# A change to a kernel

A Trainium2 kernel in Tile. Each change is traced through the code before it is run; then its result is given, and at the end why.

## The inputs

From the reference program:

~~~python
D_MODEL = 1024
BATCH = 1
SEQ = 256
DEPTH = 2
N_HEADS = 16
HEAD_DIM = 64
ATTN_DIM = N_HEADS * HEAD_DIM
ROT_DIM = HEAD_DIM // 4
ROPE_THETA = 500000.0
D_FF = 2816
FFN_RESIDUAL_WEIGHT = 0.5
N_A_LAYERS = DEPTH // 2
N_B_LAYERS = DEPTH - N_A_LAYERS
DILATION_PAIRS = ((128, 1), (512, 4), (2048, 16))
MOBA_BLOCK = 256
MOBA_TOPK = 3
MOBA_Q_CHUNK = 32
RMS_EPS = 1e-6
kernel_name = 'hybrid_dilated_moba_yoco'
_drawn_inputs = setup_inputs
def setup_inputs(seed: int = 0) -> dict:
    key = jax.random.key(seed)
    ks = jax.random.split(key, 18)
    f32 = jnp.float32
    def w(k, shape, fan_in):
        return jax.random.normal(k, shape, f32) * (fan_in ** -0.5)
    def gain(k, shape):
        return 1.0 + 0.02 * jax.random.normal(k, shape, f32)
    return {
        'x': jax.random.normal(ks[0], (BATCH, SEQ, D_MODEL), f32),
        'ffn1_norm': gain(ks[1], (DEPTH, D_MODEL)),
        'ffn1_w_gate': w(ks[2], (DEPTH, D_MODEL, D_FF), D_MODEL),
        'ffn1_w_up': w(ks[3], (DEPTH, D_MODEL, D_FF), D_MODEL),
        'ffn1_w_down': w(ks[4], (DEPTH, D_FF, D_MODEL), D_FF),
        'mix_norm': gain(ks[5], (DEPTH, D_MODEL)),
        'ffn2_norm': gain(ks[6], (DEPTH, D_MODEL)),
        'ffn2_w_gate': w(ks[7], (DEPTH, D_MODEL, D_FF), D_MODEL),
        'ffn2_w_up': w(ks[8], (DEPTH, D_MODEL, D_FF), D_MODEL),
        'ffn2_w_down': w(ks[9], (DEPTH, D_FF, D_MODEL), D_FF),
        'a_w_qkv': w(ks[10], (N_A_LAYERS, D_MODEL, 3 * ATTN_DIM), D_MODEL),
        'a_w_o': w(ks[11], (N_A_LAYERS, ATTN_DIM, D_MODEL), ATTN_DIM),
        'kv_norm': gain(ks[12], (D_MODEL,)),
        'kv_w': w(ks[13], (D_MODEL, 2 * ATTN_DIM), D_MODEL),
        'b_w_q': w(ks[14], (N_B_LAYERS, D_MODEL, ATTN_DIM), D_MODEL),
        'b_w_o': w(ks[15], (N_B_LAYERS, ATTN_DIM, D_MODEL), ATTN_DIM),
        'final_norm': gain(ks[16], (D_MODEL,)),
    }
def setup_inputs(seed=0):
    import zlib
    import numpy as np
    out = dict(_drawn_inputs(seed))
    spreads = {}
    factors = {'ffn1_norm': 4.464,
     'mix_norm': 6.527,
     'ffn2_norm': 5.076,
     'kv_norm': 8.0,
     'final_norm': 2.859}
    for name, (base, spread) in spreads.items():
        noise = np.random.default_rng([zlib.crc32(name.encode()), seed]).standard_normal(out[name].shape)
        drawn = base * np.exp(spread * noise) if base else spread * noise
        out[name] = __import__('jax').numpy.asarray(drawn.astype(out[name].dtype))
    for name, factor in factors.items():
        out[name] = (out[name] * factor).astype(out[name].dtype)
    return out
~~~

## The kernel

This version passes the check below.

~~~python
from contextlib import ExitStack
import numpy as np
import concourse.bass as bass
import concourse.tile as tile
from concourse import mybir
from concourse.masks import make_identity
from concourse._compat import with_exitstack
F32 = mybir.dt.float32
F32R = mybir.dt.float32r
AF = mybir.ActivationFunctionType
ALU = mybir.AluOpType
P = 128
S = 256
NT = S // P
D = 1024
KD = D // P
F = 2816
KF = F // P
H = 16
DH = 64
HG = 4
NG = H // HG
ROT = 16
HALF = ROT // 2
LEAD = 4
SEVEN = {"f11": {1: 1, 3: 3, 5: 5, 7: 7}}
for f in ("f10", "f20", "f21"):
    SEVEN[f] = {0: 1, 1: 2, 3: 4, 5: 6, 7: 10}
EPS = 1e-6
SCALE = DH ** -0.5
BIG = 1e30
GAINS = [("ffn1_norm", 0), ("mix_norm", 0), ("ffn2_norm", 0), ("kv_norm", None),
         ("ffn1_norm", 1), ("mix_norm", 1), ("ffn2_norm", 1)]
def shape_constants():
    inv = np.float32(500000.0) ** (-np.arange(HALF, dtype=np.float32) / np.float32(HALF))
    ang = np.arange(S, dtype=np.float32)[:, None] * inv.astype(np.float32)[None, :]
    cos, sin = np.cos(ang).astype(np.float32), np.sin(ang).astype(np.float32)
    rot = np.zeros((NT, P, 2, ROT), np.float32)
    for t in range(NT):
        c, s = cos[t * P:(t + 1) * P], sin[t * P:(t + 1) * P]
        rot[t, :, 0] = np.concatenate([c, c], axis=1)
        rot[t, :, 1] = np.concatenate([-s, s], axis=1)
    diff = np.arange(S)[:, None] - np.arange(S)[None, :]
    causal = diff >= 0
    count = np.zeros((S, S), np.float32)
    for window, dil in ((128, 1), (512, 4), (2048, 16)):
        count += causal & (diff <= window) & (diff % dil == 0)
    masks = np.zeros((2, P, 3 * P), np.float32)
    for i, c in enumerate((count, causal.astype(np.float32))):
        with np.errstate(divide="ignore"):
            m = np.where(c > 0, np.log(np.maximum(c, 1)) / SCALE, -BIG).astype(np.float32)
        masks[i, :, :P] = m[:P, :P]
        masks[i, :, P:] = m[P:]
    return rot, masks
@with_exitstack
def trunk(ctx: ExitStack, tc: tile.TileContext, a: dict, out: bass.AP):
    nc = tc.nc
    PS = bass.MemoryType.PSUM
    const = ctx.enter_context(tc.tile_pool(name="const", bufs=1))
    rawp = ctx.enter_context(tc.tile_pool(name="rawp", bufs=4))
    wp = ctx.enter_context(tc.tile_pool(name="wp", bufs=8))
    xp = ctx.enter_context(tc.tile_pool(name="xp", bufs=1))
    ap_ = ctx.enter_context(tc.tile_pool(name="ap", bufs=22))
    ep = ctx.enter_context(tc.tile_pool(name="ep", bufs=5))
    pp = ctx.enter_context(tc.tile_pool(name="pp", bufs=2))
    sp = ctx.enter_context(tc.tile_pool(name="sp", bufs=4))
    accp = ctx.enter_context(tc.tile_pool(name="accp", bufs=5, space=PS))
    trp = ctx.enter_context(tc.tile_pool(name="trp", bufs=3, space=PS))
    def atile(shape, dt=F32, name="a"):
        return ap_.tile(shape, dt, tag="a", name=name)
    def acc(name):
        return accp.tile([P, 512], F32, tag="acc", name=name)
    def flat(ap):
        return ap.rearrange("p c n -> p (c n)")
    def parts_of(hi, lo, src, scale=1.0, later=None):
        def rest():
            if isinstance(scale, float):
                return nc.vector.tensor_sub(lo, src, hi.bitcast(F32))
            return nc.vector.scalar_tensor_tensor(lo, src, scale, hi.bitcast(F32), op0=ALU.mult, op1=ALU.subtract)
        first = nc.scalar.activation(hi, src, AF.Copy, scale=scale)
        (later or (lambda call: call()))(rest)
        return first
    def etile(name, dt=F32):
        return ep.tile([P, S], dt, tag="e", name=name)
    def trt(name):
        return trp.tile([P, 512], F32, tag="tr", name=name)
    h = const.tile([P, NT, D], F32, name="h")
    gT = const.tile([P, len(GAINS) * KD], F32, name="gT")
    nc.scalar.dma_start(gT, a["gains"])
    BF16 = mybir.dt.bfloat16
    fill = const.tile([P, 512], BF16, name="fill")
    nc.vector.memset(fill, 1.0)
    busy = trt("busy")
    for i in range(8):
        nc.tensor.matmul(busy, fill[:, :P], fill, start=True, stop=True)
    ones = const.tile([P, P], F32, name="ones")
    nc.vector.memset(ones, 1.0)
    expo = const.tile([P, 1], F32, name="expo")
    nc.vector.memset(expo, -0.5)
    def table(func, after):
        scrap = sp.tile([P, 1], F32, tag="scrap", name="scrap")
        nc.scalar.activation(scrap, after, func, scale=0.0)
    table(AF.Silu, expo)
    ident = const.tile([P, P], F32, name="ident")
    make_identity(nc, ident)
    rot = const.tile([P, NT, 2, ROT], F32, name="rot")
    masks = const.tile([P, 2, 3 * P], F32, name="masks")
    def late_constants():
        nc.sync.dma_start(rot, a["rot"].rearrange("t p c n -> p t c n"))
        nc.sync.dma_start(masks, a["masks"].rearrange("i p n -> p i n"))
    def unit(name, k, n, srcs):
        raw = rawp.tile([P, k, n], F32, tag="raw", name=f"raw_{name}")
        for dst, src in srcs:
            nc.sync.dma_start(raw if dst is None else raw[:, :, dst], src)
        return pieces_of(name, raw, k, n)
    def pieces_of(name, raw, k, n):
        pieces = []
        for j in range(0, k, 1024 // n):
            kk = min(1024 // n, k - j)
            wh = wp.tile([P, kk, n], F32R, tag="wh", name=f"wh_{name}_{j}")
            wl = wp.tile([P, kk, n], F32R, tag="wl", name=f"wl_{name}_{j}")
            r = raw[:, j:j + kk, :]
            nc.scalar.activation(wh, r, AF.Copy)
            nc.vector.tensor_sub(wl, r, wh.bitcast(F32))
            for i in range(kk):
                pieces.append((wh[:, i, :], wl[:, i, :]))
        return pieces
    def rows(w, k0, k, c0, n):
        return w[k0 * P:(k0 + k) * P, c0:c0 + n].rearrange("(k p) n -> p k n", p=P)
    def product(accs, xh, xl, ws, first, last):
        for ac, (wh, wl) in zip(accs, ws):
            nc.tensor.matmul(ac, xh, wh, start=first(ac) if callable(first) else first, stop=False)
        for ac, (wh, wl) in zip(accs, ws):
            nc.tensor.matmul(ac, xh, wl, start=False, stop=False)
        for ac, (wh, wl) in zip(accs, ws):
            nc.tensor.matmul(ac, xl, wh, start=False, stop=last)
    def products_t(acs, wss, xs, first, last):
        for ac, ws in zip(acs, wss):
            for i, ((wh, wl), x) in enumerate(zip(ws, xs)):
                nc.tensor.matmul(ac, wh, flat(x), start=first and i == 0, stop=False)
        for ac, ws in zip(acs, wss):
            for i, ((wh, wl), x) in enumerate(zip(ws, xs)):
                nc.tensor.matmul(ac[:, :S], wl, x[:, 0, :], start=False, stop=last and i == len(ws) - 1)
    pairs = {}
    def gain(k, gi, name, src, tag="x"):
        if k % 2 == 0:
            pairs[tag] = xp.tile([P, 2, 2, S], F32R, tag=f"{tag}{k // 2}", name=f"x_{name}_{k}")
        x = pairs[tag][:, k % 2]
        g = gT[:, gi * KD + k:gi * KD + k + 1]
        parts_of(x[:, 0, :], x[:, 1, :], src, g)
        return x
    class Rows:
        def __init__(self, xs):
            self.xs = xs
        def __getitem__(self, t):
            return [tuple(x[:, i, t * P:(t + 1) * P] for i in range(2)) for x in self.xs]
    class Norm:
        def __init__(self, gi, name, also=None):
            self.gi, self.name, self.also = gi, name, also
            self.x, self.x2, self.col, self.row, self.late = [], [], None, None, []
        def scale(self, k, src):
            self.x.append(gain(k, self.gi, self.name, src))
        def finish(self):
            v = sp.tile([P, NT], F32, tag="var", name=f"v_{self.name}")
            nc.vector.scalar_tensor_tensor(v, self.sums[:, :, 0], EPS, self.sums[:, :, 1], op0=ALU.add, op1=ALU.add)
            r = sp.tile([P, NT], F32, tag="rms", name=f"c_{self.name}")
            nc.gpsimd.tensor_tensor(r, v, expo.to_broadcast([P, NT]), op=ALU.pow)
            half = sp.tile([P, NT], F32, tag="half", name=f"half_{self.name}")
            nc.vector.tensor_scalar_mul(half, r, 0.5)
            self.col = [r[:, t:t + 1] for t in range(NT)]
            self.half = [half[:, t:t + 1] for t in range(NT)]
        def spread(self, bank=trt):
            ps = bank(f"row_{self.name}")[:, :S]
            for t in range(NT):
                diag = ep.tile([P, P], F32, tag="e", name=f"diag_{self.name}_{t}")
                nc.vector.tensor_scalar_mul(diag, ident, self.col[t])
                nc.tensor.matmul(ps[:, t * P:(t + 1) * P], ones, diag, start=True, stop=True)
            self.row = sp.tile([P, S], F32, tag="row", name=f"r_{self.name}", bufs=1)
            nc.vector.tensor_copy(self.row, ps)
        def part(self, t, c):
            if not c and not t:
                self.sums = sp.tile([P, NT, 2], F32, tag="sums", name=f"sums_{self.name}")
            junk = atile([P, 512], name=f"sq_{self.name}_{t}{c}")
            nc.scalar.activation(junk, h[:, t, c * 512:(c + 1) * 512], AF.Square, scale=D ** -0.5,
                                 accum_out=self.sums[:, t, c:c + 1])
        def turn(self, c):
            trs = []
            for j in range(2):
                tr = trt(f"x_{self.name}_{c}{j}")
                for i in range(2):
                    k = 4 * c + 2 * j + i
                    for t in range(NT):
                        nc.tensor.transpose(tr[:, (2 * i + t) * P:(2 * i + t + 1) * P], h[:, t, k * P:(k + 1) * P], ident)
                    src = tr[:, i * S:(i + 1) * S]
                    self.scale(k, src)
                    if self.also is not None:
                        self.x2.append(gain(k, self.also, f"{self.name}2", src, "kx"))
        def last(self):
            if self.late is not None:
                self.turn(1)
                self.late = None
                self.finish()
        def done(self, t, c):
            self.part(t, c)
            if (t, c) == (0, 1):
                self.turn(0)
    class Agenda:
        def __init__(self):
            self.now, self.calls = 0.0, []
            self.hot, self.behind = (), {}
        def mark(self, ins):
            self.behind[ins.ins.engine] = ins.ins.name
            return ins
        def queue(self, ins):
            name = self.behind.get(ins.ins.engine)
            if name is not None:
                tc.add_manual_dep(ins.ins, name, mybir.DependencyInfo(mybir.DependencyClass.NoSync, mybir.DependencyReason.DATA))
        def clear(self, ahead=1.4):
            for at, call, _ in self.calls:
                if call in self.hot and at <= self.now + ahead:
                    return at - self.now + 0.01
            return 0.0
        def after(self, wait, call, *args):
            self.calls.append((self.now + wait, call, args))
            self.calls.sort(key=lambda c: c[0])
        def soon(self, call):
            self.after(0.7, call)
        def freed(self, rest):
            self.after(0.7, lambda: self.mark(rest()))
        def run_next(self):
            at, call, args = self.calls.pop(0)
            self.now = max(self.now, at)
            call(*args)
        def run(self, steps):
            for cost in steps:
                if cost is None:
                    self.run_next()
                    continue
                self.now += cost
                while self.calls and self.calls[0][0] <= self.now:
                    self.run_next()
    class Pieces:
        def __init__(self, specs, agenda):
            self.specs, self.raws, self.parts, self.rest = specs, [], [], []
            self.agenda, self.asked = agenda, 0
        def load(self, u):
            while len(self.raws) <= min(u, len(self.specs) - 1):
                name, k, n, srcs = self.specs[len(self.raws)]
                raw = rawp.tile([P, k, n], F32, tag="raw", name=f"raw_{name}")
                for dst, src in srcs:
                    nc.sync.dma_start(raw if dst is None else raw[:, :, dst], src)
                self.raws.append(raw)
        def split(self, i):
            end = 2 * len(self.specs)
            while self.asked <= min(i, end - 1):
                m = self.asked
                self.load(m // 2 + 2)
                self.asked += 1
                self.agenda.after(self.agenda.clear(), self.emit, m)
        def emit(self, i):
            end = 2 * len(self.specs)
            while len(self.parts) <= i:
                m = len(self.parts)
                u, j = divmod(m, 2)
                self.load(u + 2)
                name, k, n, _ = self.specs[u]
                k //= 2
                raw = self.raws[u][:, j * k:j * k + k]
                wh, wl = [wp.tile([P, k, n], F32R, tag=tag, name=f"{tag}_{name}_{j}") for tag in ("wh", "wl")]
                self.agenda.queue(nc.scalar.activation(wh, raw, AF.Copy))
                self.parts.append([(wh[:, r, :], wl[:, r, :]) for r in range(k)])
                self.rest.append(lambda wl=wl, raw=raw, wh=wh: self.agenda.queue(nc.vector.tensor_sub(wl, raw, wh.bitcast(F32))))
                while len(self.rest) > (m < end - 1):
                    self.rest.pop(0)()
        def __getitem__(self, i):
            self.split(i + LEAD)
            end = 2 * len(self.specs)
            self.emit(min(i + 1, end - 1))
            return self.parts[i]
    TURNED = [(0, 0, 0, 512), (1, 0, 0, 512), (0, 1, 0, 512), (1, 1, 0, 512)]
    STRAIGHT = [(0, 0, 0, 512), (0, 1, 0, 512), (1, 0, 0, 512), (1, 1, 0, 512)]
    def split(name, src, n):
        wh, wl = [wp.tile([P, n], F32R, tag=tag, name=f"{tag}_{name}") for tag in ("wh", "wl")]
        nc.scalar.activation(wh, src, AF.Copy)
        def rest():
            nc.vector.tensor_sub(wl, src, wh.bitcast(F32))
        return [(wh[:, i:i + 512], wl[:, i:i + 512]) for i in range(0, n, 512)], rest
    def weight_sums(name, j, raw, tag):
        both = [xp.tile([P, 2, 512], F32, tag=f"{tag}{2 * (j % 2) + i}", name=f"t_{name}_{i}") for i in range(2)]
        (t1, t3), (t2, t4) = [(b[:, 0], b[:, 1]) for b in both]
        nc.vector.tensor_sub(both[0], raw[:, :, 512:], raw[:, 0, :].rearrange("p (c n) -> p c n", n=512))
        nc.vector.tensor_sub(t2, raw[:, 1, 512:], t1)
        nc.vector.tensor_sub(t4, raw[:, 1, :512], t2)
        return both
    def pair_of_rows(name, w, u):
        raw = rawp.tile([P, 2, D], F32, tag="raw", name=f"raw_{name}_{u}")
        nc.sync.dma_start(raw, rows(w, 2 * u, 2, 0, D))
        return raw
    def sevenths(name, raw, both):
        (b11,), one = split(f"{name}_a", raw[:, 0, :512], 512)
        one()
        (b21, b22), two = split(f"{name}_b", raw[:, 1, :], 1024)
        two()
        (w1, w3), three = split(f"{name}_c", flat(both[0]), 1024)
        three()
        (w2, w4), four = split(f"{name}_d", flat(both[1]), 1024)
        four()
        return b11, b21, b22, w1, w3, w2, w4
    def down(name, w, blocks, sums, scale, segs, done, tail=4, halved=False, ready=(), inside={}):
        seven = SEVEN[name[:3]]
        order = [u for u in range(KF // 2) if u not in seven.values()]
        order = [seven[i] if i in seven else order.pop(0) for i in range(KF // 2)]
        accs = {(t, c): acc(f"dn_{name}_{t}_{c}") for t, c, _, _ in segs}
        p1, p5, p7 = [trt(f"dn_{name}_p{i}") for i in (1, 5, 7)]
        p6 = acc(f"dn_{name}_p6")
        held, begun = [], []
        def begins(ac):
            new = all(ac is not b for b in begun)
            begun.append(ac)
            return new
        def lhs(k, t):
            return [blocks[k][:, i, t * P:(t + 1) * P] for i in range(2)]
        def cols(ws, c, o=0, n=512):
            return tuple(w[:, c * 512 + o:c * 512 + o + n] for w in ws)
        def close(t, c, ac, o=0):
            hc = h[:, t, c * 512 + o:c * 512 + o + ac.shape[1]]
            nc.vector.scalar_tensor_tensor(hc, ac, scale[t], hc, op0=ALU.mult, op1=ALU.add)
        def gather():
            close(0, 0, p1)
            u, v = [atile([P, 512], name=f"u_{name}_{i}") for i in range(2)]
            nc.scalar.activation(u, p1, AF.Copy)
            nc.vector.tensor_add(u, p6, u)
            close(0, 1, u)
            close(0, 1, p5)
            nc.vector.tensor_add(v, p7, u)
            close(1, 0, v)
            close(1, 1, v)
            close(1, 1, p5)
        for i, u in enumerate(order):
            if i in inside:
                inside[i]()
            if i in seven:
                j = list(seven).index(i)
                raw = pair_of_rows(name, w, u)
                both = ready[j] if j < len(ready) else weight_sums(f"{name}_{u}", j, raw, "x" if name[:3] == "f11" else "kx")
                b11, b21, b22, w1, w3, w2, w4 = sevenths(f"{name}_{u}", raw, both)
                a11, a12, a22 = lhs(2 * u, 0), lhs(2 * u + 1, 0), lhs(2 * u + 1, 1)
                s1, s2, s3, s4 = [[sums[j][:, i, n] for i in range(2)] for n in range(4)]
                last = j == len(seven) - 1
                for ac, x, b, mine in ((p1, a11, b11, True), (accs[0, 0], a12, b21, False), (accs[0, 1], s4, b22, False),
                                       (p5, s1, w1, True), (p7, s3, w3, True), (p6, s2, w2, True), (accs[1, 0], a22, w4, False)):
                    product([ac], *x, [b], begins, last and mine)
                if last:
                    gather()
                continue
            for n, ws in enumerate(unit(f"{name}_{u}", 2, D, [(None, rows(w, 2 * u, 2, 0, D))])):
                k = 2 * i + n
                if k < KF - tail:
                    for t in range(NT):
                        ends = halved and t == 1 and k == 2 * max(set(range((KF - tail) // 2)) - set(seven)) + 1
                        for cs in ([0], [1]) if ends else ([0, 1],):
                            product([accs[t, c] for c in cs], *lhs(2 * u + n, t), [cols(ws, c) for c in cs], begins, ends and cs == [1])
                else:
                    held.append((2 * u + n, ws, k == KF - tail, k == KF - 1))
        if halved:
            close(1, 1, accs[1, 1])
        for t, c, _, _ in segs:
            split_ = halved and (t, c) == (1, 1)
            for o, n in ((0, 256), (256, 256)) if split_ else ((0, 512),):
                ac = trt(f"dn_{name}_{t}_{c}_{o}")[:, :n] if split_ else accs[t, c]
                for k, ws, head, end in held:
                    product([ac], *lhs(k, t), [cols(ws, c, o, n)], split_ and head, end)
                close(t, c, ac, o)
                done(t, c, o, n)
    def joined(ac, name):
        s = etile(f"j_{name}")
        nc.scalar.activation(s, ac[:, S:], AF.Copy)
        nc.vector.tensor_add(s, ac[:, :S], s)
        return s
    def ffn_blocks(name, wg, wu, wd, norm, opening=False):
        blocks, ready = [], []
        seven = SEVEN[name]
        pairs = list(seven.values())
        def both(f, pair):
            acs = [acc(f"{name}_{n}{f}") for n in "gu"]
            cols = slice(f % 2 * P, (f % 2 + 1) * P)
            products_t(acs, [[(wh[:, cols], wl[:, cols]) for wh, wl in w] for w in pair], norm.x, True, True)
            return acs
        def join(f, gate, up):
            return f, joined(gate, f"{name}_g{f}"), joined(up, f"{name}_u{f}")
        def close(f, g, u):
            nc.vector.tensor_mul(g, g, norm.row)
            nc.scalar.activation(g, g, AF.Silu)
            nc.vector.tensor_mul(g, g, u)
            x = atile([P, 2, S], F32R, name=f"act_{name}_{f}")
            parts_of(x[:, 0], x[:, 1], g)
            blocks.append(x)
            gs.append(g)
            if f % 2 and f // 2 in pairs[:4]:
                add_up(f // 2, *gs[-2:])
        def add_up(u, g0, g1):
            s = pp.tile([P, 4, P], F32, tag="pT", name=f"s_{name}_{u}")
            a11, a21, a12, a22 = [g[:, t * P:(t + 1) * P] for g in (g0, g1) for t in range(NT)]
            nc.vector.tensor_add(s[:, 0], a21, a22)
            nc.vector.tensor_sub(s[:, 1], s[:, 0], a11)
            nc.vector.tensor_sub(s[:, 2], a11, a21)
            nc.vector.tensor_sub(s[:, 3], a12, s[:, 1])
            if len(sums) < 4:
                x = ap_.tile([P, 2, 4, P], F32R, tag=f"qk{'hl'[len(sums) % 2]}", name=f"sums_{name}_{u}", bufs=2)
            else:
                x = xp.tile([P, 2, 4, P], F32R, tag="x0", name=f"sums_{name}_{u}")
            parts_of(x[:, 0], x[:, 1], s)
            sums.append(x)
        done, gs, sums = [], [], []
        def close_all():
            if done and norm.row is None:
                norm.spread()
            for args in done:
                close(*join(*args))
            done.clear()
        def open_four():
            fs = range(4)
            acs = [[(trt if i > 2 or (i == 2 and n == "u") else acc)(f"{name}_{n}{i}") for n in "gu"] for i in fs]
            xT = [xp.tile([P, 2, S], F32, tag=f"kx{i}", name=f"xT_{i}") for i in range(4)]
            raws = [[rawp.tile([P, 4, 512], F32, tag="raw", name=f"raw_{n}{i}") for n in "gu"] for i in range(2)]
            steps = [(0, 1), (1, 1), (2, 2), (4, 2), (6, 2)]
            for k, kk in steps:
                for queue, dst, src in ((nc.sync, xT[k // 2][:, k % 2:k % 2 + kk], a["xT"][:, k:k + kk, :]),
                                        (nc.sync, raws[k // 4][0][:, k % 4:k % 4 + kk], rows(wg, k, kk, 0, 512)),
                                        (nc.sync, raws[k // 4][1][:, k % 4:k % 4 + kk],
                                         rows(wu, k, kk, 0, 512))):
                    queue.dma_start(dst, src)
            nc.sync.dma_start(h, a["x"].rearrange("(t p) d -> p t d", p=P))
            ws = {}
            def wide(k, i, b):
                nc.tensor.matmul(acs[i][b], ws[k][b][0][:, i * P:(i + 1) * P], flat(norm.x[k]), start=k == 0, stop=False)
            def narrow(k, i, b):
                nc.tensor.matmul(acs[i][b][:, :S], ws[k][b][1][:, i * P:(i + 1) * P], norm.x[k][:, 0, :],
                                 start=False, stop=k == KD - 1)
            for k, kk in steps:
                ks = range(k, k + kk)
                for i in ks:
                    norm.scale(i, xT[i // 2][:, i % 2, :])
                if k % 2 == 0:
                    tiles = [[wp.tile([P, 2, 512], F32R, tag=tag, name=f"{tag}_{n}0_{k}") for tag in ("wh", "wl")] for n in "gu"]
                for (wh, wl), raw in zip(tiles, raws[k // 4]):
                    part, raw = slice(k % 2, k % 2 + kk), raw[:, k % 4:k % 4 + kk]
                    nc.scalar.activation(wh[:, part], raw, AF.Copy)
                    nc.vector.tensor_sub(wl[:, part], raw, wh[:, part].bitcast(F32))
                for i in ks:
                    ws[i] = [(wh[:, i % 2], wl[:, i % 2]) for wh, wl in tiles]
                if k + kk < KD:
                    for i in ks:
                        for call in (wide, narrow):
                            for b in range(2):
                                for f in fs:
                                    call(i, f, b)
            for c in range(2):
                for t in range(NT):
                    norm.part(t, c)
            norm.late = None
            norm.finish()
            held = None
            for f in fs:
                for call in (wide, narrow):
                    for i in ks:
                        for b in range(2):
                            call(i, f, b)
                if f == 1:
                    norm.spread(acc)
                    close(*held)
                held = join(f, *acs[f])
                if f:
                    close(*held)
        if opening:
            open_four()
        for f in range(4 if opening else 0, KF, 2):
            ws = zip(*[unit(f"{name}_{n}{f}", KD, S, [(None, rows(w, 0, KD, f * P, S))])
                       for n, w in (("g", wg), ("u", wu))])
            if f == 0:
                acs = [[(trt if i and n == "u" else acc)(f"{name}_{n}{i}") for n in "gu"] for i in range(2)]
                for k, pair in enumerate(ws):
                    if k == 1:
                        norm.last()
                    for i in range(2):
                        for ac, (wh, wl) in zip(acs[i], pair):
                            cols = slice(i * P, (i + 1) * P)
                            products_t([ac], [[(wh[:, cols], wl[:, cols])]], norm.x[k:k + 1], k == 0, k == KD - 1)
                if norm.col is None:
                    norm.finish()
                done += [(i, *acs[i]) for i in range(2)]
                continue
            pair = list(zip(*ws))
            if f in (14, 18) and len(pairs) > 4:
                j = len(ready)
                ready.append(weight_sums(f"{name}_s{j}", j, pair_of_rows(f"{name}_s", wd, pairs[j]), "kx"))
            for i in (f, f + 1):
                acs = both(i, pair)
                close_all()
                done.append((i, *acs))
        close_all()
        inside = {3: lambda: add_up(pairs[4], *gs[2 * pairs[4]:2 * pairs[4] + 2])} if len(pairs) > 4 else {}
        return blocks, sums, ready, inside
    def ffn(name, layer, which, norm, after, opening=False):
        wg, wu, wd = (a[f"ffn{which}_w_{n}"][layer] for n in ("gate", "up", "down"))
        blocks, sums, ready, inside = ffn_blocks(name, wg, wu, wd, norm, opening)
        if which == 1:
            table(AF.Exp, blocks[-1][:, 0, 0:1].bitcast(F32))
        down(f"{name}_d", wd, blocks, sums, norm.half, TURNED, lambda t, c, o, n: after.done(t, c),
             ready=ready, inside=inside)
    def out_x(name, pieces, base, blocks, norm, tail=3):
        accs = [acc(f"ot_{name}_{t}{c}") for t, c, _, _ in TURNED]
        def step(i, k, ws):
            t, c, _, _ = TURNED[i]
            product([accs[i]], *[blocks[k][:, j, t * P:(t + 1) * P] for j in range(2)],
                    [tuple(w[:, c * 512:(c + 1) * 512] for w in ws)], k == 0, k == KD - 1)
        for k in range(KD - tail):
            ws = pieces[base + k][0]
            while len(blocks) <= k:
                yield None
            for i in range(4):
                step(i, k, ws)
                yield 0.68
        held = [(k, pieces[base + k][0]) for k in range(KD - tail, KD)]
        while len(blocks) < KD:
            yield None
        for i, (t, c, _, _) in enumerate(TURNED):
            for k, ws in held:
                step(i, k, ws)
            hc = h[:, t, c * 512:(c + 1) * 512]
            nc.vector.tensor_add(hc, accs[i], hc)
            norm.done(t, c)
    def rotate(v, t, name):
        n = v.shape[1]
        cs = rot[:, t, 0:1, :].to_broadcast([P, n, ROT])
        sn = rot[:, t, 1:2, :].to_broadcast([P, n, ROT])
        ta = sp.tile([P, n, ROT], F32, tag="rota", name=f"ra_{name}", bufs=2)
        tb = sp.tile([P, n, ROT], F32, tag="rotb", name=f"rb_{name}", bufs=2)
        nc.vector.tensor_mul(ta, v[:, :, :ROT], cs)
        nc.vector.tensor_mul(tb[:, :, :HALF], v[:, :, HALF:ROT], sn[:, :, :HALF])
        nc.vector.tensor_mul(tb[:, :, HALF:], v[:, :, :HALF], sn[:, :, HALF:])
        nc.vector.tensor_add(v[:, :, :ROT], ta, tb)
    def attention(agenda, operands, mask, name, blocks):
        segs = [slice(t * P, t * P + (t + 1) * P) for t in range(NT)]
        owns = [slice(i * DH, (i + 1) * DH) for i in range(2)]
        sms, pTs, outs = {}, {}, {}
        def scores(p):
            g, b = divmod(p, HG // 2)
            (hi, lo), _ = operands(g)
            ps = [trt(f"s_{name}{p}_{i}") for i in range(2)]
            for t, seg in enumerate(segs):
                for n, (q, k) in enumerate(((hi, hi), (hi, lo), (lo, hi))):
                    for i, own in enumerate(owns):
                        nc.tensor.matmul(ps[i][:, seg], q[own, b, t, :],
                                         k[own, 2 + b].rearrange("p t n -> p (t n)")[:, :(t + 1) * P],
                                         start=n == 0, stop=n == 2)
            nm = sp.tile([P, 2, NT], F32, tag="nm", name=f"nm_{name}{p}")
            ls = sp.tile([P, 2, NT], F32, tag="ls", name=f"ls_{name}{p}")
            for i in range(2):
                sm = sms[p, i] = atile([P, 3 * P], name=f"sm_{name}{p}_{i}")
                for t, seg in enumerate(segs):
                    agenda.mark(nc.vector.tensor_tensor_reduce(sm[:, seg], ps[i][:, seg], mask[:, seg], scale=-SCALE, scalar=3e38,
                                                               op0=ALU.add, op1=ALU.min, accum_out=nm[:, i, t:t + 1]))
                agenda.after(0.7 + 0.7 * i, soften, sm, nm[:, i], ls[:, i], p >= H // 2 - 2)
        def soften(sm, nm, ls, last):
            for t, seg in enumerate(segs):
                nc.scalar.activation(sm[:, seg], sm[:, seg], AF.Exp, bias=nm[:, t:t + 1], scale=-1.0,
                                     accum_out=ls[:, t:t + 1])
            agenda.after(1.3, scale, sm, ls, nc.vector if last else nc.gpsimd)
        def scale(sm, ls, engine):
            nc.vector.reciprocal(ls, ls)
            for t, seg in enumerate(segs):
                engine.tensor_scalar(sm[:, seg], sm[:, seg], ls[:, t:t + 1], None, op0=ALU.mult)
        def turn(p, i):
            tr = trt(f"pt_{name}{p}_{i}")[:, :3 * P]
            for n in range(3):
                nc.tensor.transpose(tr[:, n * P:(n + 1) * P], sms[p, i][:, n * P:(n + 1) * P], ident)
            pT = pTs[p, i] = pp.tile([P, 2, 3 * P], F32R, tag="pT", name=f"pT_{name}{p}_{i}")
            agenda.mark(parts_of(pT[:, 0], pT[:, 1], tr, later=agenda.freed))
        def values(p, heads=range(2)):
            g, b = divmod(p, HG // 2)
            vs = operands(g)[1]
            if heads[0] == 0:
                outs[p] = etile(f"o_{name}{p}")
            s = outs[p]
            for i in heads:
                pT = pTs[p, i]
                po = (acc if i == heads[0] else trt)(f"po_{name}{p}_{i}").rearrange("p (n s) -> p n s", n=2)
                v0, v1 = [flat(v[:, 2 * b + i]) for v in vs]
                nc.tensor.matmul(po, v0, pT[:, :, :S], start=True, stop=False)
                nc.tensor.matmul(po[:, :, P:], v1, pT[:, :, S:], start=False, stop=True)
                nc.scalar.activation(s[owns[i]], po[DH:, 0], AF.Copy)
                agenda.soon(lambda i=i, po=po: close(p, i, s, po))
        def close(p, i, s, po):
            for n in range(2):
                nc.vector.tensor_add(s[owns[i]], po[:DH, n], s[owns[i]])
            if i == 1:
                x = atile([P, 2, S], F32R, name=f"oT_{name}{p}")
                agenda.after(1.4, lambda: parts_of(x[:, 0], x[:, 1], s, later=lambda rest: agenda.soon(lambda: arrived(x, rest))))
        def arrived(x, rest):
            rest()
            blocks.append(x)
            if len(blocks) == KD:
                table(AF.Silu, x[:, 0, 0:1].bitcast(F32))
        return scores, turn, values
    def mixer(name, segs, plan, wo, mask, after):
        n = HG * DH
        blocks, heads, qks, vss = [], {}, {}, {}
        specs = []
        for i, (norm, x, parts) in enumerate(segs):
            ends = [0]
            for part in parts:
                ends.append(ends[-1] + part[3])
            for k0 in range(0, KD, 4):
                specs.append((f"{''.join(part[0] for part in parts)}{name}{i}_{k0}", 4, ends[-1],
                              [(slice(at, at + c), rows(w, k0, 4, c0, c)) for at, (_, w, c0, c, _) in zip(ends, parts)]))
        base = 2 * len(specs)
        specs += [(f"{name}o_{u}", 2, D, [(None, rows(wo, 2 * u, 2, 0, D))]) for u in range(KD // 2)]
        agenda = Agenda()
        pieces = Pieces(specs, agenda)
        scores, turn, values = attention(agenda, lambda g: (qks[g], vss.get(g)), mask, name, blocks)
        def turns(p):
            for i in range(2):
                turn(p, i)
        agenda.hot = (scores, turns)
        def turn_in(g, t):
            if t == 0:
                qks[g] = [ap_.tile([P, 4, NT, P], F32R, tag=f"qk{i}", name=f"qk{i}_{name}{g}", bufs=2) for i in "hl"]
            tr = trt(f"qt_{name}{g}_{t}")
            for i, kind in enumerate("qk"):
                s = heads[kind, g, t].rearrange("p a b -> p (a b)")
                for k in range(2):
                    at = (2 * i + k) * P
                    nc.tensor.transpose(tr[:, at:at + P], s[:, k * P:(k + 1) * P], ident)
            agenda.mark(parts_of(*[x[:, :, t, :] for x in qks[g]], tr.rearrange("p (k n) -> p k n", n=P), later=agenda.freed))
            if t == NT - 1:
                for wait, step, p in plan[g]:
                    if step == "v" and p < 4:
                        for i in range(2):
                            agenda.after(wait + 1.5 * i, values, p, [i])
                    else:
                        agenda.after(wait, {"s": scores, "t": turns, "v": values}[step], p)
        def evacuate(i, t, r, ac, parts):
            at, turned = 0, []
            wide = sum(c for kind, _, _, c, _ in parts if kind != "v")
            if wide:
                rt = atile([P, wide // DH, DH], name=f"rt_{name}{i}_{t}")
                nc.scalar.activation(flat(rt), ac[:, :wide], AF.Copy, scale=r)
                agenda.soon(lambda: rotate(rt, t, f"{name}{i}_{t}"))
            for kind, _, _, c, first in parts:
                for j in range(c // n):
                    src = ac[:, at:at + n]
                    if kind == "v":
                        v = atile([P, HG, 2, DH], F32R, name=f"vs_{name}{first + j}_{t}")
                        vss.setdefault(first + j, []).append(v)
                        parts_of(v[:, :, 0], v[:, :, 1], src.rearrange("p (j d) -> p j d", d=DH), r, later=agenda.soon)
                    else:
                        heads[kind, first + j, t] = rt[:, at // DH:at // DH + HG]
                        turned.append(first + j)
                    at += n
            for g in sorted(set(turned)):
                if ("q", g, t) in heads and ("k", g, t) in heads:
                    agenda.after(3.2, turn_in, g, t)
        def projections():
            for i, (norm, x, parts) in enumerate(segs):
                acs = [acc(f"{''.join(part[0] for part in parts)}_{name}{i}_{t}") for t in range(NT)]
                for k0 in range(0, KD, 4):
                    for t in range(NT):
                        if i == 0 and k0 == 0 and t == 1:
                            for seg in segs:
                                seg[0].last()
                        for k in range(k0, k0 + 4):
                            w = pieces[4 * i + k // 2][k % 2]
                            product([acs[t]], *x[t][k], [w], k == 0, k == KD - 1)
                            yield 0.68
                        if k0 + 4 == KD:
                            if norm.col is None:
                                norm.finish()
                            evacuate(i, t, norm.col[t], acs[t], parts)
        agenda.run(projections())
        agenda.run(out_x(f"{name}o", pieces, base, blocks, after))
    n0, n1, n2 = Norm(0, "n0"), Norm(1, "n1"), Norm(2, "n2")
    n3, n5, n6 = Norm(4, "n3", 3), Norm(5, "n5"), Norm(6, "n6")
    ffn("f10", 0, 1, n0, n1, opening=True)
    late_constants()
    xs = Rows(n1.x)
    w, n = a["a_w_qkv"][0], HG * DH
    qk = [(n1, xs, [("q", w, g * n, n, g), ("k", w, H * DH + g * n, n, g)]) for g in range(NG)]
    v = [(n1, xs, [("v", w, 2 * H * DH + g * n, 2 * n, g)]) for g in (0, 2)]
    def steps(g):
        return [(3.0, "s", 2 * g), (8.0, "s", 2 * g + 1), (11.0, "t", 2 * g), (13.8, "v", 2 * g),
                (16.5, "t", 2 * g + 1), (19.3, "v", 2 * g + 1)]
    def ending(at):
        return [(at + 2.8 * i + wait, step, 4 + i) for i in range(4) for wait, step in ((0.0, "t"), (2.4, "v"))]
    mixer("a", [qk[0], v[0], qk[1], qk[2], qk[3], v[1]],
          [steps(0), steps(1), [(2.5, "s", 4), (7.0, "s", 5)], [(2.2, "s", 6), (5.7, "s", 7)] + ending(7.4)],
          a["a_w_o"][0], masks[:, 0, :], n2)
    ffn("f20", 0, 2, n2, n3)
    ffn("f11", 1, 1, n3, n5)
    xkv, xq = Rows(n3.x2), Rows(n5.x)
    wq, wkv = a["b_w_q"][0], a["kv_w"]
    kv = [(n3, xkv, [("k", wkv, g * n, n, g), ("v", wkv, H * DH + g * n, n, g)]) for g in range(2)]
    q = [(n5, xq, [("q", wq, g * n, 2 * n, g)]) for g in (0, 2)]
    k2, v2 = [(n3, xkv, [(kind, wkv, c0 + 2 * n, 2 * n, 2)]) for kind, c0 in (("k", 0), ("v", H * DH))]
    mixer("b", [kv[0], q[0], kv[1], k2, q[1], v2],
          [steps(0), steps(1), [], [(2.0 + 2.3 * i, "s", 4 + i) for i in range(4)] + ending(7.4)],
          a["b_w_o"][0], masks[:, 1, :], n6)
    gfin = [const.tile([P, 512], F32, name=f"gfin_{c}") for c in range(2)]
    for c in range(2):
        nc.sync.dma_start(gfin[c], a["final_norm"].rearrange("(o d) -> o d", o=1)[:, c * 512:(c + 1) * 512].to_broadcast([P, 512]))
    wd = a["ffn2_w_down"][1]
    blocks, sums, ready, inside = ffn_blocks("f21", a["ffn2_w_gate"][1], a["ffn2_w_up"][1], wd, n6)
    parts = [[], []]
    outs = [[None, None] for t in range(NT)]
    def finish_part(t, c, o, n):
        part = sp.tile([P, 1], F32, tag="ssqf", name=f"ssq_{t}_{c}_{o}", bufs=5)
        junk = atile([P, 512], name=f"sq_{t}_{c}_{o}")[:, :n]
        src = h[:, t, c * 512 + o:c * 512 + o + n]
        nc.scalar.activation(junk, src, AF.Square, scale=D ** -0.5, accum_out=part)
        parts[t].append(part)
        if o == 0:
            outs[t][c] = atile([P, 512], name=f"out_{t}_{c}")
        nc.vector.tensor_mul(outs[t][c][:, o:o + n], src, gfin[c][:, o:o + n])
        if c * 512 + o + n == D:
            finish(t)
    def finish(t):
        v = sp.tile([P, 1], F32, tag="varf", name=f"var_{t}")
        nc.gpsimd.tensor_scalar(v, parts[t][0], parts[t][1], EPS, op0=ALU.add, op1=ALU.add)
        for part in parts[t][2:]:
            nc.gpsimd.tensor_tensor(v, v, part, op=ALU.add)
        r = sp.tile([P, 1], F32, tag="rmsf", name=f"rms_{t}")
        nc.gpsimd.tensor_tensor(r, v, expo, op=ALU.pow)
        nc.scalar.activation(outs[t][0], outs[t][0], AF.Copy, scale=r)
        nc.vector.tensor_scalar_mul(outs[t][1], outs[t][1], r)
        for c in range(2):
            (nc.scalar, nc.sync)[c].dma_start(out[0, t * P:(t + 1) * P, c * 512:(c + 1) * 512], outs[t][c])
    down("f21_d", wd, blocks, sums, n6.half, STRAIGHT, finish_part, halved=True, ready=ready, inside=inside)
_INS = ["ffn1_w_gate", "ffn1_w_up", "ffn1_w_down", "ffn2_w_gate", "ffn2_w_up", "ffn2_w_down",
        "a_w_qkv", "a_w_o", "kv_w", "b_w_q", "b_w_o", "final_norm"]
def kernel(**inputs):
    import concourse.bacc as bacc
    from concourse.bass_utils import run_bass_kernel_spmd
    nc = bacc.Bacc("TRN2", target_bir_lowering=False, num_devices=1, dynamic_dma_scratch_size=1024)
    rot, masks = shape_constants()
    x = np.asarray(inputs["x"])[0]
    xT = x.T.reshape(KD, P, S).transpose(1, 0, 2)
    rows = [np.asarray(inputs[n] if layer is None else inputs[n][layer]) for n, layer in GAINS]
    gains = np.concatenate([g.reshape(KD, P) for g in rows]).T
    arrays, args = {}, {}
    for name, v in [(n, inputs[n]) for n in _INS] + [("x", x), ("xT", xT), ("gains", gains), ("rot", rot), ("masks", masks)]:
        v = np.ascontiguousarray(v)
        arrays[f"in_{name}_dram"] = v
        args[name] = nc.dram_tensor(f"in_{name}_dram", v.shape, mybir.dt.from_np(v.dtype), kind="ExternalInput").ap()
    out = nc.dram_tensor("out_0_dram", (1, S, D), F32, kind="ExternalOutput").ap()
    with tile.TileContext(nc) as tc:
        trunk(tc, args, out)
    r = run_bass_kernel_spmd(nc, [arrays], core_ids=[0])
    return r.results[0]["out_0_dram"]
~~~

## The check

Each version is built for the chip and then run in the instruction-level simulator with its race detector on. The run must end, and the outputs must be finite and agree with the reference within bounds. A version can fail by a data race, a semaphore race, a deadlock, NaN or inf, wrong values, a read of memory that it has not written, or a refusal by the build. The simulator fills memory that was never written with NaN and refuses most reads of bytes that still belong to an earlier tile. Tile gives a tile its slot at its first write; tiles of one tag take their slots in the order in which the code first writes them, while other ready work may be reordered; a deadlock over slots is found when the kernel is built. The race detector takes semaphore waits and drains, with what follows from them, as order. Queue order serves between TensorE's matmuls and transposes, except in the row-tile case below; on another engine it does not order a compute instruction's write after an earlier compute instruction's read, whatever the distance. It also counts as data races, when nothing orders them, two engines on one PSUM bank and 32-partition quadrant, reads included; two matmuls from different row tiles of one tiling mode into one bank and quadrant; and two Pool instructions in which different Q7 cores both read or both write the same 16 partitions, the cores being counted from each operand's start partition. A wait on an engine's compute instruction covers its earlier compute instructions. Most reads of SBUF or PSUM bytes last written under another tensor's name are refused, padding included.

## Change 1, to the kernel above

~~~diff
--- before.py
+++ after.py
@@ -544,24 +544,28 @@
         segs = [slice(t * P, t * P + (t + 1) * P) for t in range(NT)]
         owns = [slice(i * DH, (i + 1) * DH) for i in range(2)]
         sms, pTs, outs = {}, {}, {}
-        def scores(p):
-            g, b = divmod(p, HG // 2)
+        def scores(g):
             (hi, lo), _ = operands(g)
-            ps = [trt(f"s_{name}{p}_{i}") for i in range(2)]
-            for t, seg in enumerate(segs):
-                for n, (q, k) in enumerate(((hi, hi), (hi, lo), (lo, hi))):
-                    for i, own in enumerate(owns):
-                        nc.tensor.matmul(ps[i][:, seg], q[own, b, t, :],
-                                         k[own, 2 + b].rearrange("p t n -> p (t n)")[:, :(t + 1) * P],
-                                         start=n == 0, stop=n == 2)
-            nm = sp.tile([P, 2, NT], F32, tag="nm", name=f"nm_{name}{p}")
-            ls = sp.tile([P, 2, NT], F32, tag="ls", name=f"ls_{name}{p}")
-            for i in range(2):
-                sm = sms[p, i] = atile([P, 3 * P], name=f"sm_{name}{p}_{i}")
-                for t, seg in enumerate(segs):
-                    agenda.mark(nc.vector.tensor_tensor_reduce(sm[:, seg], ps[i][:, seg], mask[:, seg], scale=-SCALE, scalar=3e38,
-                                                               op0=ALU.add, op1=ALU.min, accum_out=nm[:, i, t:t + 1]))
-                agenda.after(0.7 + 0.7 * i, soften, sm, nm[:, i], ls[:, i], p >= H // 2 - 2)
+            first = [bank(f"s_{name}{g}_0{i}") for i, bank in enumerate((trt, acc))]
+            rest = [trt(f"s_{name}{g}_1{i}") for i in range(2)]
+            def bank(b, i, t):
+                return rest[i][:, b * S:(b + 1) * S] if t else first[i][:, b * P:(b + 1) * P]
+            for b in range(2):
+                for t in range(NT):
+                    for n, (q, k) in enumerate(((hi, hi), (hi, lo), (lo, hi))):
+                        for i, own in enumerate(owns):
+                            nc.tensor.matmul(bank(b, i, t), q[own, b, t, :], k[own, 2 + b].rearrange("p t n -> p (t n)")[:, :(t + 1) * P],
+                                             start=n == 0, stop=n == 2)
+            for b in range(2):
+                p = g * HG // 2 + b
+                nm = sp.tile([P, 2, NT], F32, tag="nm", name=f"nm_{name}{p}")
+                ls = sp.tile([P, 2, NT], F32, tag="ls", name=f"ls_{name}{p}")
+                for i in range(2):
+                    sm = sms[p, i] = atile([P, 3 * P], name=f"sm_{name}{p}_{i}")
+                    for t, seg in enumerate(segs):
+                        agenda.mark(nc.vector.tensor_tensor_reduce(sm[:, seg], bank(b, i, t), mask[:, seg], scale=-SCALE, scalar=3e38,
+                                                                   op0=ALU.add, op1=ALU.min, accum_out=nm[:, i, t:t + 1]))
+                    agenda.after(0.7 + 0.7 * (2 * b + i), soften, sm, nm[:, i], ls[:, i], p >= H // 2 - 2)
         def soften(sm, nm, ls, last):
             for t, seg in enumerate(segs):
                 nc.scalar.activation(sm[:, seg], sm[:, seg], AF.Exp, bias=nm[:, t:t + 1], scale=-1.0,
@@ -688,12 +692,11 @@
     qk = [(n1, xs, [("q", w, g * n, n, g), ("k", w, H * DH + g * n, n, g)]) for g in range(NG)]
     v = [(n1, xs, [("v", w, 2 * H * DH + g * n, 2 * n, g)]) for g in (0, 2)]
     def steps(g):
-        return [(3.0, "s", 2 * g), (8.0, "s", 2 * g + 1), (11.0, "t", 2 * g), (13.8, "v", 2 * g),
-                (16.5, "t", 2 * g + 1), (19.3, "v", 2 * g + 1)]
+        return [(3.5, "s", g), (11.0, "t", 2 * g), (13.8, "v", 2 * g), (17.5, "t", 2 * g + 1), (20.3, "v", 2 * g + 1)]
     def ending(at):
         return [(at + 2.8 * i + wait, step, 4 + i) for i in range(4) for wait, step in ((0.0, "t"), (2.4, "v"))]
     mixer("a", [qk[0], v[0], qk[1], qk[2], qk[3], v[1]],
-          [steps(0), steps(1), [(2.5, "s", 4), (7.0, "s", 5)], [(2.2, "s", 6), (5.7, "s", 7)] + ending(7.4)],
+          [steps(0), steps(1), [(2.5, "s", 2)], [(2.5, "s", 3)] + ending(7.4)],
           a["a_w_o"][0], masks[:, 0, :], n2)
     ffn("f20", 0, 2, n2, n3)
     ffn("f11", 1, 1, n3, n5)
@@ -703,7 +706,7 @@
     q = [(n5, xq, [("q", wq, g * n, 2 * n, g)]) for g in (0, 2)]
     k2, v2 = [(n3, xkv, [(kind, wkv, c0 + 2 * n, 2 * n, 2)]) for kind, c0 in (("k", 0), ("v", H * DH))]
     mixer("b", [kv[0], q[0], kv[1], k2, q[1], v2],
-          [steps(0), steps(1), [], [(2.0 + 2.3 * i, "s", 4 + i) for i in range(4)] + ending(7.4)],
+          [steps(0), steps(1), [], [(2.0 + 4.0 * i, "s", 2 + i) for i in range(2)] + ending(7.8)],
           a["b_w_o"][0], masks[:, 1, :], n6)
     gfin = [const.tile([P, 512], F32, name=f"gfin_{c}") for c in range(2)]
     for c in range(2):
~~~

### Trace

1. The diff, hunk by hunk.
- Hunk 1: `scores` now takes a group `g` and handles both pairs `b`. It uses four PSUM tiles: `first[0]` (tag tr), `first[1]` (tag acc), `rest[0..1]` (tag tr). It takes two `nm`/`ls` pairs and four `sm` (tag a) per call. The soften delays are 0.7·(2b+i)+0.7.
- Hunk 2: `steps(g)` has one "s" and later t/v times for pair 2g+1. The plans of mixer a use "s" 2 and "s" 3.
- Hunk 3: the plan of mixer b has "s" 2 at 2.0, "s" 3 at 6.0 and `ending(7.8)`.

2. Name scope. `scores` defines a local `bank` after the line `for i, bank in enumerate((trt, acc))`. The comprehension target is local to the comprehension, so `bank(...)` there calls `trt` or `acc`. `p = g * HG // 2 + b` parses as (4g)//2+b = 2g+b, matching `divmod(p, HG // 2)` in `values`.

3. Shapes and accumulation. For t=0 the output is `first[i][:, b*128:(b+1)*128]`, with rhs width 128 and `segs[0]` = 0:128. For t=1 it is `rest[i][:, b*256:(b+1)*256]`, with rhs width 256 and `segs[1]` = 128:384. Does the b=1 `start=True` spoil b=0 in the same bank? It clears bits only, and the b=0 group reached n=2 earlier in TensorE order. The reduces read only written columns (0:256 of `first`, 0:512 of `rest`).

4. Row tiles. `owns[0]` (partitions 0:64) writes `first[0]` and `rest[0]`; `owns[1]` writes `first[1]` and `rest[1]`. All four tiles are live together, so each row tile has its own banks.

5. Timeline of mixer a. Each product costs 0.68 and each segment has 16 products (10.88). Segment i evacuates t=0 at 10.88i+8.16 and t=1 at 10.88(i+1).
- g0: `turn_in(0,1)` ≈14.1, s0 17.6, t0 25.1, v0 27.9/29.4, t1 31.6, v1 34.4/35.9.
- g1: `turn_in` at 33.1 and 35.84, s1 39.3, t2 46.8, v2 49.6/51.1, t3 53.3, v3 56.1/57.6.
- g2: `turn_in(2,1)` 46.7, s2 49.2.
- g3: `turn_in` at 54.9 and 57.6, s3 60.1. t4 comes at 65.0, v4 67.4, t5 67.8, v5 70.2, t6 70.6, v6 73.0, t7 73.4, v7 75.8.

6. Tag acc, 5 slots. At s3 the segment-5 `acs` (2) plus `first[1]` make 3, and an earlier `po` is closed by 58.3. `first[1]` is freed by reduces emitted in the same call. From 65.28 `out_x` holds 4 accs, which leaves one for `values`. The latest score call is at 60.1, so no `first[1]` competes with them.

7. Tag tr, 3 slots. `scores` needs all three. Can an earlier holder depend on later work?
- s0 (17.6): `qt` of 14.1 is released by `freed` at 14.8.
- s1 (39.3): `po` for v1 head 1 is an acc tile, since `heads=[1]` gives `i == heads[0]`. `qt` of 35.84 is freed at 36.6.
- s2 (49.2): t2's two tiles from 46.8 are freed at about 47.5.
- s3 (60.1): `qt` of 57.6 is freed at 58.3.
The next tr users wait only on reduces already emitted.

8. Tags nm and ls, 4 slots each. Each call takes 2. s2's last soften is at 49.2+2.8=52.0 and its scale at 53.3; s3 comes at 60.1. In mixer b, s2's last scale is at +2.0+2.8+1.3=+6.1 and s3 is at +6.0, so at most four are live, which `bufs=4` holds. g1's tiles are long released.

9. Tag a, 22 slots, mixer a. Count the holders whose release is emitted later.
- At s3 (60.1): `vs` of g0 (last read 35.9) and g1 (57.6) are free. `oT` blocks 0..3 (4, held to `out_x`), `sm` p4,p5 (4) and the new p6,p7 (4) make 12. The `rt` tiles are released by `turn_in` at 57.6.
- Segment 5 adds 4 `vs`, giving at most 16, and the `sm` drain as the `oT` arrive.
- At 54.4: `oT` 0..2 (3), `vs` g1 (2), `sm` 4,5 (4) and `rt` (2) make 11.
Every count is under 22.

10. Mixer b. Segment 1 (`q[0]`) brings q for groups 0 and 1 together.
- `turn_in(0,·)` runs at 22.2 and 25.0. Group 1 needs k from segment 2, so it runs at 33.1 and 35.84.
- g0: s 28.5, t0 36.0, v0 38.8/40.3, t1 42.5, v1 45.3/46.8.
- g1: s 39.3, t2 46.8, and so on up to v3 57.6.
- Segment 4 gives groups 2 and 3 at 54.9 and 57.6. s2 is at 59.6, s3 63.6, t4 65.4, v4 67.8, t6 71.0.
At 36.0, `qt_1_1` (35.84, released at ≈36.6) plus t0's two tiles make 3 tr, which fits. At s1 (39.3), v0 head 0's `po` is acc, so acc holds 2 `acs` + `po` + `first[1]` = 4.

11. qk tags, bufs=2. `qkh`/`qkl` for groups 2 and 3 are both written at 54.9. They need the slots of g0 and g1, last read by s0 (28.5) and s1 (39.3), both emitted before. In mixer a, g2 at 44.0 needs g0's slot (free since 17.6) and g3 at 54.9 needs g1's (free since 39.3).

12. s3 of mixer b at 63.6. acc holds the segment-5 `acs` (2) plus `first[1]`. The `out_x` accs are first written from 65.28. `acs[0]` is released by the `soon` call near 63.3 and `acs[1]` near 66. With `first[1]` released by its reduces, `out_x` gets its 4 slots, and the fifth goes to `po` at 67.8.

13. Tag a at 63.6 in mixer b: `oT` 0..3 (4), `sm` 4..7 (8) and `vs` t=0 (2) make 14, then 16. The `rt` tiles are gone by 57.6.

14. Is every `sm` scaled, in emission order, before `turn` reads it?
- Mixer a: s3 at ≈60.5; p7's last soften at +2.8 and scale at +1.3 give ≈65, well before t7 at 73.4. p4,p5 are finished by 54, before t4.
- Mixer b: s2 at 59.6; p4 is done by 59.6+1.4+1.3=62.3 and p5 by 63.7, plus rounding to 0.68 steps, against t4 at 65.4 and t5 at 68.2. p6 is done by ≈67 and p7 by ≈69, against t6 at 71.0.
- `steps`: s at 3.5; p=2g is done by ≈6.2+1.4 against t at 11.0, and p=2g+1 by ≈9 against 17.5.
`after` uses `self.now`, which lags due times by under 0.68 per hop, inside every margin.

15. Pairing of t and v with tag pT, 2 slots. t at 17.5 follows v head 1 at 15.3, and v at 20.3 follows the `freed` call at 18.2. Across groups in mixer b, v1 head 1 falls at 25.0+21.8 and t2 at 35.84+11.0, which needs exact times.
- `turn_in(0,1)` is due 21.76+3.2=24.96 and runs at the step 25.16, so v1 head 1 is due 46.96.
- `turn_in(1,1)` is due 35.84 and runs at 36.04, so t2 is due 47.04.
- Both fire at step 47.6 in sorted order, v first. The evacuation at 21.76 follows the yield, so these times hold.
`pTs[1,1]` is therefore read before t2's second `pT` needs its slot. t0 is due 36.16 and runs at 36.72; `qt`'s `freed` call is due 36.74 and is emitted later, but the three tr slots suffice. In mixer a, v3 (≈57.8) is far from t4.

16. Block order. The `arrived` order stays p0..p7, because the v times rise monotonically in both mixers.

17. Weighing. No fault follows from the trace. The riskiest new accesses are the three tr slots taken at once by `first[0]` and `rest`, closed by the reduces in the same call, and the 0.08 margin between `values(1,[1])` and `turns(2)` in mixer b, closed by `self.calls.sort`. A slot deadlock from the `queue` edges or scheduler ordering is the remaining risk. The forecast is a pass.

Verdict before the run: it passes the check (chance of passing: 66 in 100).

### Result

The version passed the check. It also gave the right result on a Trainium2 chip.

## Why change 1 passed

A near version failed with a data race:

~~~text
PsumBankConflict: PSUM bank conflict (core 0): PE WRITE(s_a0_2140) and the earlier PE WRITE(s_a0_2140) both use PSUM bank 6, partitions 0-31, and nothing orders them: the earlier instruction is PE instruction #1077 and engine PE is only synchronized with PE instructions through #1042. PSUM collision: two Tensor Engine matmuls from different row tiles (stationary operands at SBUF partitions 0 and 64, tiling mode 64x128) write the same PSUM bank quadrant (partitions 0-127 and 0-127) without ordering. The PE array runs different row tiles of one tiling mode concurrently; on trn2 this is NRT error 1004 (PSUM_COLLISION) at 4 or more fp32 columns per matmul and silently wrong sums at 1-2 columns.
[cut]
~~~

From that version to this one:

~~~diff
--- before.py
+++ after.py
@@ -547,8 +547,8 @@
         def scores(g):
             (hi, lo), _ = operands(g)
-            first = trt(f"s_{name}{g}")
-            rest = [trt(f"s_{name}{g}_{b}") for b in range(2)]
+            first = [bank(f"s_{name}{g}_0{i}") for i, bank in enumerate((trt, acc))]
+            rest = [trt(f"s_{name}{g}_1{i}") for i in range(2)]
             def bank(b, i, t):
-                return rest[b][:, i * S:(i + 1) * S] if t else first[:, (2 * b + i) * P:(2 * b + i + 1) * P]
+                return rest[i][:, b * S:(b + 1) * S] if t else first[i][:, b * P:(b + 1) * P]
             for b in range(2):
                 for t in range(NT):
~~~

The change could most easily have broken on the PSUM layout of the four heads in `scores`. The innermost loop `for i, own in enumerate(owns)` alternates matmuls whose stationary operands `q[own, b, t, :]` start at partitions 0 and 64. These are two row tiles of one tiling mode, and both write partitions 0-127. The deciding rule is in the check's text, in the message and in the Trainium skill ("PSUM — Partial Sum Buffer"): different row tiles of one tiling mode must not write one bank and quadrant unsynchronised, and queue order does not separate them.

The near version chose the bank by `b` or not at all: `first[:, (2 * b + i) * P:(2 * b + i + 1) * P]` and `rest[b][:, i * S:(i + 1) * S]`. Both row tiles wrote the single tile `first`, named `f"s_{name}{g}"`, which is the `s_a0` of the message. It is hit at t=0 of the first call. `rest[b]` has the same fault; the printed part of the message, which is cut, does not show it.

The passing version indexes tiles by `i`: `rest[i][:, b * S:(b + 1) * S] if t else first[i][:, b * P:(b + 1) * P]`. That takes four live banks while tag tr has 3 slots, so `first[1]` comes from `acc`. The original kernel was protected the same way by `ps[i]`.

The trace in hindsight. Step 4 decided it: each row tile has its own banks. Step 17 ranked tr slots and a 0.08 margin as riskiest instead.

Step 9: "At 54.4: `oT` 0..2 (3)" is false. Head 1 of `values(2)` is due at 36.04+13.8+1.5=51.34 and runs at 51.68. `close` runs at 53.04, before `evacuate` at 54.4, and the `oT` write runs at 55.08, so two are written. The same step's "`oT` blocks 0..3 (4" at s3 is false too: head 1 of `values(3)` is due at 57.84 and runs at 58.48, its `close` runs at 59.84 and the `oT` write at 61.88, after s3 at 60.52, so three are written. That `close` is also later than the 58.3 of step 6, though still before s3. Both counts stay under 22.

Step 15 is right: both calls fire at step 47.6, and the sort on 46.96 and 47.04 puts the `values` call first.

The build settles the slot-deadlock doubt left in step 17.

To carry over. When a change repacks matmul outputs into shared PSUM tiles, check the start partition of each matmul's stationary operand and confirm that the tile is chosen by the same index as the row tile, so that operands of one tiling mode at partitions 0 and 64 never write one bank and quadrant unsynchronised.
